# GLA loop: a third gate buffer, an earlier signal for the value halves, and a later place for the output finish

A Trainium2 kernel in raw Bass, reviewed for correctness before it was run.

## The reference

~~~python
import math
import jax, jax.numpy as jnp
from jax import lax
import numpy as np
D_MODEL = 1024
BATCH = 1
SEQ = 1024
DEPTH = 1
CHUNK = 64
Q_BLOCK = 128
D_MIX = D_MODEL
GLA_WIDTH = D_MIX // 2
GLA_HEADS = 4
GLA_DV = GLA_WIDTH // GLA_HEADS
GLA_DK = GLA_DV // 2
GLA_LOWRANK = 16
GLA_TAU = 16.0
DIFF_WIDTH = D_MIX - GLA_WIDTH
DIFF_HEADS = 4
DIFF_DV = DIFF_WIDTH // DIFF_HEADS
DIFF_DQK = DIFF_DV // 2
ROPE_DIM = DIFF_DQK // 4
ROPE_THETA = 500000.0
MEM_LEN = 256
CROSS_HEADS = 4
CROSS_DH = D_MODEL // CROSS_HEADS
EPS = 1e-6
GLA_QK = GLA_HEADS * GLA_DK
DIFF_QK = DIFF_HEADS * 2 * DIFF_DQK
IN_SPLITS = (GLA_QK, GLA_QK, GLA_WIDTH, GLA_WIDTH, GLA_LOWRANK,
             DIFF_QK, DIFF_QK, DIFF_WIDTH, DIFF_WIDTH)
D_IN = 2 * GLA_QK + 2 * GLA_WIDTH + GLA_LOWRANK + 2 * DIFF_QK + 2 * DIFF_WIDTH
kernel_name = "hybrid_gla_diffattn_parallel_heads"
def rmsnorm(x, w):
    xf = x.astype(jnp.float32)
    y = xf * lax.rsqrt(jnp.mean(xf * xf, axis=-1, keepdims=True) + EPS)
    return (y * w.astype(jnp.float32)).astype(x.dtype)
def head_rmsnorm(o, w):
    o = o.astype(jnp.float32)
    return o * lax.rsqrt(jnp.mean(o * o, axis=-1, keepdims=True) + EPS) * w.astype(jnp.float32)
def split_cols(proj):
    outs, start = [], 0
    for width in IN_SPLITS:
        outs.append(proj[..., start:start + width])
        start += width
    return outs
def rope_tables(positions):
    pos = positions.astype(jnp.float32)
    inv_freq = ROPE_THETA ** (-(jnp.arange(0, ROPE_DIM, 2, dtype=jnp.float32) / ROPE_DIM))
    ang = pos[..., None] * inv_freq
    cos = jnp.concatenate([jnp.cos(ang), jnp.cos(ang)], axis=-1)
    sin = jnp.concatenate([jnp.sin(ang), jnp.sin(ang)], axis=-1)
    return cos, sin
def partial_rope(t, cos, sin):
    t = t.astype(jnp.float32)
    rot, rest = t[..., :ROPE_DIM], t[..., ROPE_DIM:]
    half = ROPE_DIM // 2
    r1, r2 = rot[..., :half], rot[..., half:]
    c = cos[:, :, None, None, :]
    s = sin[:, :, None, None, :]
    rotated = rot * c + jnp.concatenate([-r2, r1], axis=-1) * s
    return jnp.concatenate([rotated, rest], axis=-1)
def gla_chunked(q, k, v, g):
    B, S = q.shape[0], q.shape[1]
    N = S // CHUNK
    def to_chunks(t):
        return t.astype(jnp.float32).reshape(B, N, CHUNK, GLA_HEADS, -1).transpose(0, 3, 1, 2, 4)
    q, k, v, g = to_chunks(q), to_chunks(k), to_chunks(v), to_chunks(g)
    q = q * (GLA_DK ** -0.5)
    G = jnp.cumsum(g, axis=3)
    q_dec = q * jnp.exp(G)
    k_inv = k * jnp.exp(-G)
    causal = jnp.tril(jnp.ones((CHUNK, CHUNK), dtype=bool))
    scores = jnp.einsum('bhncd,bhnsd->bhncs', q_dec, k_inv)
    scores = jnp.where(causal, scores, 0.0)
    o_intra = jnp.einsum('bhncs,bhnse->bhnce', scores, v)
    G_last = G[:, :, :, -1:, :]
    kv_chunk = jnp.einsum('bhncd,bhnce->bhnde', k * jnp.exp(G_last - G), v)
    decay = jnp.exp(G_last[:, :, :, 0, :])
    def step(state, inp):
        dec, kv = inp
        return dec[..., None] * state + kv, state
    init = jnp.zeros((B, GLA_HEADS, GLA_DK, GLA_DV), jnp.float32)
    _, states = lax.scan(step, init, (decay.transpose(2, 0, 1, 3), kv_chunk.transpose(2, 0, 1, 3, 4)))
    states = states.transpose(1, 2, 0, 3, 4)
    o_inter = jnp.einsum('bhncd,bhnde->bhnce', q_dec, states)
    o = o_intra + o_inter
    return o.transpose(0, 2, 3, 1, 4).reshape(B, S, GLA_HEADS, GLA_DV)
def diff_attention(q, k, v, lam):
    B, S = q.shape[0], q.shape[1]
    NB = S // Q_BLOCK
    qh = q.astype(jnp.float32).transpose(0, 2, 3, 1, 4)
    kh = k.astype(jnp.float32).transpose(0, 2, 3, 1, 4)
    vh = v.astype(jnp.float32).transpose(0, 2, 1, 3)
    key_chunk = jnp.arange(S) // CHUNK
    q_blocks = qh.reshape(B, DIFF_HEADS, 2, NB, Q_BLOCK, DIFF_DQK).transpose(3, 0, 1, 2, 4, 5)
    scale = DIFF_DQK ** -0.5
    def one_block(args):
        qb, bi = args
        qpos = bi * Q_BLOCK + jnp.arange(Q_BLOCK)
        allowed = key_chunk[None, :] <= (qpos // CHUNK)[:, None]
        s = jnp.einsum('bhmqd,bhmkd->bhmqk', qb, kh) * scale
        s = jnp.where(allowed, s, -jnp.inf)
        p = jax.nn.softmax(s, axis=-1)
        a = p[:, :, 0] - lam * p[:, :, 1]
        return jnp.einsum('bhqk,bhke->bhqe', a, vh)
    o = lax.map(one_block, (q_blocks, jnp.arange(NB)))
    return o.transpose(1, 0, 3, 2, 4).reshape(B, S, DIFF_HEADS, DIFF_DV)
def cross_attention(h, mem_n, w_q, w_kv, w_o):
    B, S, _ = h.shape
    M = mem_n.shape[1]
    q = (h @ w_q).reshape(B, S, CROSS_HEADS, CROSS_DH)
    kv = mem_n @ w_kv
    k = kv[..., :D_MODEL].reshape(B, M, CROSS_HEADS, CROSS_DH)
    v = kv[..., D_MODEL:].reshape(B, M, CROSS_HEADS, CROSS_DH)
    s = jnp.einsum('bqhd,bkhd->bhqk', q, k).astype(jnp.float32) * (CROSS_DH ** -0.5)
    p = jax.nn.softmax(s, axis=-1).astype(v.dtype)
    o = jnp.einsum('bhqk,bkhd->bqhd', p, v).reshape(B, S, D_MODEL)
    return o @ w_o
def setup_inputs(seed: int = 0) -> dict:
    key = jax.random.key(seed)
    ks = jax.random.split(key, 24)
    f32 = jnp.float32
    nrm = lambda k, shape, scale: jax.random.normal(k, shape, f32) * scale
    x = jax.random.normal(ks[0], (BATCH, SEQ, D_MODEL), f32)
    mem = jax.random.normal(ks[1], (BATCH, MEM_LEN, D_MODEL), f32)
    start = jax.random.randint(ks[2], (BATCH, 1), 0, 1024, dtype=jnp.int32)
    positions = (start + jnp.arange(SEQ, dtype=jnp.int32)[None, :]).astype(jnp.int32)
    return {
        "x": x,
        "mem": mem,
        "positions": positions,
        "norm_mix_w": 1.0 + nrm(ks[3], (DEPTH, D_MODEL), 0.02),
        "w_in": nrm(ks[4], (DEPTH, D_MODEL, D_IN), D_MODEL ** -0.5),
        "w_alpha2": nrm(ks[5], (DEPTH, GLA_LOWRANK, GLA_QK), GLA_LOWRANK ** -0.5),
        "b_alpha2": nrm(ks[6], (DEPTH, GLA_QK), 0.1),
        "gla_norm_w": 1.0 + nrm(ks[7], (DEPTH, GLA_DV), 0.02),
        "lam_q1": nrm(ks[8], (DEPTH, DIFF_DQK), 0.1),
        "lam_k1": nrm(ks[9], (DEPTH, DIFF_DQK), 0.1),
        "lam_q2": nrm(ks[10], (DEPTH, DIFF_DQK), 0.1),
        "lam_k2": nrm(ks[11], (DEPTH, DIFF_DQK), 0.1),
        "diff_norm_w": 1.0 + nrm(ks[12], (DEPTH, DIFF_DV), 0.02),
        "w_out": nrm(ks[13], (DEPTH, D_MIX, D_MODEL), D_MIX ** -0.5),
        "norm_cross_w": 1.0 + nrm(ks[14], (DEPTH, D_MODEL), 0.02),
        "norm_mem_w": 1.0 + nrm(ks[15], (DEPTH, D_MODEL), 0.02),
        "w_cq": nrm(ks[16], (DEPTH, D_MODEL, D_MODEL), D_MODEL ** -0.5),
        "w_ckv": nrm(ks[17], (DEPTH, D_MODEL, 2 * D_MODEL), D_MODEL ** -0.5),
        "w_co": nrm(ks[18], (DEPTH, D_MODEL, D_MODEL), D_MODEL ** -0.5),
        "final_norm_w": 1.0 + nrm(ks[19], (D_MODEL,), 0.02),
    }
def reference(x, mem, positions, norm_mix_w, w_in, w_alpha2, b_alpha2, gla_norm_w,
              lam_q1, lam_k1, lam_q2, lam_k2, diff_norm_w, w_out,
              norm_cross_w, norm_mem_w, w_cq, w_ckv, w_co, final_norm_w):
    B, S, _ = x.shape
    f32 = jnp.float32
    cos, sin = rope_tables(positions)
    for l in range(DEPTH):
        h = rmsnorm(x, norm_mix_w[l])
        proj = h @ w_in[l]
        gq, gk, gv, ggate, ga, dq, dk, dv, dgate = split_cols(proj)
        g_logit = (ga @ w_alpha2[l] + b_alpha2[l]).astype(f32)
        g = jax.nn.log_sigmoid(g_logit) / GLA_TAU
        o_gla = gla_chunked(gq.reshape(B, S, GLA_HEADS, GLA_DK),
                            gk.reshape(B, S, GLA_HEADS, GLA_DK),
                            gv.reshape(B, S, GLA_HEADS, GLA_DV),
                            g.reshape(B, S, GLA_HEADS, GLA_DK))
        o_gla = head_rmsnorm(o_gla, gla_norm_w[l]) * jax.nn.silu(
            ggate.astype(f32).reshape(B, S, GLA_HEADS, GLA_DV))
        lam_init = 0.8 - 0.6 * math.exp(-0.3 * l)
        lam = (jnp.exp(jnp.sum(lam_q1[l].astype(f32) * lam_k1[l].astype(f32)))
               - jnp.exp(jnp.sum(lam_q2[l].astype(f32) * lam_k2[l].astype(f32))) + lam_init)
        q = partial_rope(dq.reshape(B, S, DIFF_HEADS, 2, DIFF_DQK), cos, sin)
        k = partial_rope(dk.reshape(B, S, DIFF_HEADS, 2, DIFF_DQK), cos, sin)
        o_diff = diff_attention(q, k, dv.reshape(B, S, DIFF_HEADS, DIFF_DV), lam)
        o_diff = head_rmsnorm(o_diff, diff_norm_w[l]) * (1.0 - lam_init) * jax.nn.silu(
            dgate.astype(f32).reshape(B, S, DIFF_HEADS, DIFF_DV))
        mixed = jnp.concatenate([o_gla.reshape(B, S, GLA_WIDTH),
                                 o_diff.reshape(B, S, DIFF_WIDTH)], axis=-1).astype(x.dtype)
        x = x + mixed @ w_out[l]
        hc = rmsnorm(x, norm_cross_w[l])
        mem_n = rmsnorm(mem, norm_mem_w[l])
        x = x + cross_attention(hc, mem_n, w_cq[l], w_ckv[l], w_co[l])
    return rmsnorm(x, final_norm_w)
_drawn_inputs = setup_inputs
def setup_inputs(seed=0):
    import zlib
    import numpy as np
    out = dict(_drawn_inputs(seed))
    spreads = {}
    factors = {'norm_mix_w': 3.011,
     'b_alpha2': 3.294,
     'gla_norm_w': 7.163,
     'lam_k1': 8.0,
     'lam_q2': 8.0,
     'diff_norm_w': 8.0,
     'norm_cross_w': 8.0,
     'norm_mem_w': 8.0,
     'final_norm_w': 2.838}
    for name, (base, spread) in spreads.items():
        noise = np.random.default_rng([zlib.crc32(name.encode()), seed]).standard_normal(out[name].shape)
        drawn = base * np.exp(spread * noise) if base else spread * noise
        out[name] = __import__('jax').numpy.asarray(drawn.astype(out[name].dtype))
    for name, factor in factors.items():
        out[name] = (out[name] * factor).astype(out[name].dtype)
    return out
~~~

## The kernel before

This version passed the check below.

Parts that the change does not touch are left out, as marked.

~~~python
import math
from contextlib import ExitStack
import numpy as np
from concourse import mybir
F32 = mybir.dt.float32
F32R = mybir.dt.float32r
BF16 = mybir.dt.bfloat16
I32 = mybir.dt.int32
U32 = mybir.dt.uint32
ALU = mybir.AluOpType
ACT = mybir.ActivationFunctionType
AX = mybir.AxisListType
P = 128
S, D, M = 1024, 1024, 256
TT, KT, MT = S // P, D // P, M // P
EPS = 1e-6
CH = 64
GH, GDK, GDV, RANK = 4, 64, 128, 16
DH_N, DQK, DV = 4, 64, 128
XH, XD = 4, 256
ROPE, THETA = 16, 500000.0
LAM_INIT = 0.8 - 0.6 * math.exp(0.0)
NPAIR = GH // 2
NCH = S // CH
GLA_STEPS, DIFF_STEPS = NPAIR * TT, DH_N * TT
NEG = -1e30
C_GQ, C_GK, C_GV, C_GG, C_GA, C_DQ = 0, 256, 512, 1024, 1536, 1552
WC = 512
NW = 13
NRAW = 4
NSTAGE = 4
NV = 11
GROUPS = [("gqk",)] + [("gla", p) for p in range(NPAIR)] + [("diff", h) for h in range(DH_N)]
GROUPS += [("ck", 0), ("ck", 1), ("cv", 0), ("cv", 1)] + [("x", p) for p in range(7)]
GROUPS += [("cq", 0), ("cq", 1), ("cq", 0), ("cq", 1)] + [("y", p) for p in range(7)]
NK = [KT // 2 if kind in ("x", "y") else KT for kind, *_ in GROUPS]
W0 = [sum(NK[:g]) for g in range(len(NK) + 1)]
GROUP_AT = [g for g, n in enumerate(NK) for _ in range(n)]
X_GROUP = GROUPS.index(("x", 0))
X_W0, X_END = W0[X_GROUP], W0[X_GROUP + 7]
Y_GROUP = GROUPS.index(("y", 0))
SUM_SLOT = (X_W0 + 11) % NW
OUT_SUMS = ((0, 2), (2, 3), (0, 2, 3), (0, 1, 2, 3))
PRODUCT_WEIGHTS = {"x": ("b0", "s2", "s1", "s3", "s0", "b3", "b1"), "y": ("b0", "b1", "s2", "s1", "s3", "s0", "b3")}
OUT_ADDENDS = [(which, n) for n in range(4) for which in range(4) if n < len(OUT_SUMS[which])]
# ... lines 46 to 60 left out
SLOT, SLOT_BEFORE = weight_slots()
PROJ_SPLIT = [GLA_STEPS + n for n in (1, 2, 3, 4, TT + 4, 2 * TT + 4, 3 * TT + 4)]
SIDE_BANK = [GLA_STEPS + n for n in (1, 3, TT + 4, 2 * TT + 4, 3 * TT + 4)]
def group_stages():
    use = [[("G0", n, k) for n in range(2) for k in range(KT)]]
    use += [[("proj", p * TT + t) for t in range(TT)] for p in range(NPAIR)]
    use += [[("proj", GLA_STEPS + h * TT + t) for t in range(TT)] for h in range(DH_N)]
    use += [[("K", 4 * g + c) for c in range(4)] for g in range(2)]
    use += [[("V", g, m) for m in range(MT)] for g in range(2)]
# ... lines 70 to 73 left out
def stages():
# ... lines 75 to 83 left out
    plan += [*normed(4), ("w", 3), *normed(5), ("const2",), ("ga", 0)]
    plan += [("G0", 0, 0), *normed(6), ("G0", 0, 1), ("z", 0), ("w", 4), *normed(7), ("gate", 0), *tr(4)]
    plan += [("w", 5), ("G0", 0, 2), *tr(5), ("w", 6), ("gsum", 0), ("G0", 0, 3), *tr(6), ("w", 7), ("G0", 0, 4), *tr(7)]
    plan += [("gexp", 0), ("G0", 0, 5), ("gdec", 0), ("w", 8), ("G0", 0, 6), ("w", 9), ("G0", 0, 7), ("w", 10)]
    plan += [("G0e", 0, c) for c in range(4)]
    plan += [("ga", 1), *normed(TT), ("w", 11), ("G0", 1, 0), ("z", 1), ("w", 12), ("ang",), ("gate", 1), ("G0", 1, 1)]
    plan += [*normed(TT + 1), ("G0", 1, 2), *tr(TT), ("w", 13), ("gsum", 1), ("G0", 1, 3), ("w", 14)]
    plan += [("G0", 1, 4), *tr(TT + 1), ("gexp", 1), ("w", 15), ("gdec", 1), ("G0", 1, 5), ("glaprep",), ("qk", 0)]
    plan += [("G0", 1, 6), ("kdT", 0), ("G0", 1, 7), ("sin",)] + [("G0e", 1, c) for c in range(4)]
    plan.extend([("rope",), ("proj", 0), ("gmul", 0)])
    for s in range(GLA_STEPS):
        plan.append(("scp", s))
        if s:
            plan.append(("ovar", s - 1))
        plan.extend([("sc", s), ("kv", s)])
        if s + 1 < GLA_STEPS:
            plan.extend([("qk", s + 1), ("kdT", s + 1)])
        passed = [("ofin", s - 1)] if s else []
        if s + 1 < GLA_STEPS:
            plan.extend([*passed, ("proj", s + 1), ("gmul", s + 1), ("o", s)])
        else:
            plan.extend([*passed, ("proj", s + 1), ("o", s)])
    plan.extend([("ovar", GLA_STEPS - 1), ("proja", GLA_STEPS + 1), ("TQK", 0), ("proj", GLA_STEPS + 1)])
    plan.append(("ofin", GLA_STEPS - 1))
    def turned_maps(i):
        return [("T", i, g) for g in range(i % TT // 4 + 1)]
    def turned_tile(n):
        more = [("loadm", (n + 2) % TT, (n + 2) // TT)] if n + 2 < 2 * TT else []
        return [("MT", n % TT, n // TT), *more]
    last = DIFF_STEPS - 1
    n_turned = 0
    plan.extend([("S", 0), ("max", 0), ("E", 0), ("comb", 0)])
    plan.extend([("proja", GLA_STEPS + 2), ("TQK", 1), ("proj", GLA_STEPS + 2)])
    for i in range(last):
        plan.append(("S", i + 1))
# ... lines 119 to 129 left out
        if i + 3 < DIFF_STEPS:
            if i + 3 > DIFF_STEPS - TT and not split:
                plan.append(("proja", GLA_STEPS + i + 3))
                plan.extend(turned_tile(n_turned))
                n_turned += 1
            plan.append(("proj", GLA_STEPS + i + 3))
            if i + 3 > DIFF_STEPS - TT and split:
                plan.extend(turned_tile(n_turned))
# ... lines 138 to 259 left out
def with_weights(plan):
    use = group_stages()
    place = {stage: n for n, stage in enumerate(plan)}
    def behind(stage):
        n = place[stage]
        if stage[0] == "proj" and stage[1] > GLA_STEPS:
            while plan[n][0] != "E":
                n += 1
# ... lines 268 to 326 left out
PLAN = with_weights(stages())
SEEN = {}
NTH = {}
# ... lines 330 to 340 left out
TQK_BANK = [1, 7] + [7 if i % TT < 4 else 1 for i in range(DIFF_STEPS - 2)]
TR = rings({"T", "MT", "HT", "PT"})
TURN_ACT = rings({"T", "HT", "PT"})
SPLIT_X = rings({"xa"})
SUMMED = {stage: n for n, stage in enumerate(
# ... lines 346 to 350 left out
RELOADS = [stage for stage in PLAN if stage[0] == "MT"]
RELOAD = {stage: n for n, stage in enumerate(RELOADS)}
PJ = rings({"K", "V", "X", "Q", "O", "Y"})
PJ_BANKS = (0, 2, 3, 1)
GROUP_OF = {stage: g for g, use in enumerate(group_stages()) for stage in use}
FIRST_USE = {use[0] for use in group_stages()}
LAST_USE = {use[-1] for use in group_stages()}
SPLIT = rings({"Ke", "V", "Qe"})
MIXED = rings({"O"})
SPLIT_Y = rings({"ya"})
SUMMED_Y = {stage: n for n, stage in enumerate(
# ... lines 362 to 381 left out
LATE_BANK, LATE_BEFORE = late_banks()
# ... lines 383 to 395 left out
EVICTED = evictions()
PROJ_DONE = own_signals({"proj"})
LATE_DONE = own_signals({"K", "V", "X", "Q", "O", "Y"})
# ... lines 399 to 401 left out
def state_no(s, n):
    return s // TT * (NCH - 1) + n
def wait(eng, sem, value):
    if value > 0:
        eng.wait_ge(sem, value)
def build(nc, a, out):
    with ExitStack() as ctx:
        def sb(name, shape, dt=F32, stack=ctx):
            return stack.enter_context(nc.sbuf_tensor(name, shape, dt))
        def sem(name):
            return ctx.enter_context(nc.semaphore(name))
        bank0 = ctx.enter_context(nc.psum_tensor("bank0", [P, 512], F32))
        bank1 = ctx.enter_context(nc.psum_tensor("bank1", [P, 512], F32))
        wide = ctx.enter_context(nc.psum_tensor("banks2to5", [P, 4, 512], F32))
        last2 = ctx.enter_context(nc.psum_tensor("banks6to7", [P, 2, 512], F32))
        banks = [bank0[:, :], bank1[:, :]] + [wide[:, j, :] for j in range(4)] + [last2[:, j, :] for j in range(2)]
        rows = ExitStack()
        mixT = sb("mixT", [P, KT, S], F32, rows)
# ... lines 420 to 449 left out
        var_o = sb("var_o", [P, 2, 2])
        rs_o = sb("rs_o", [P, 2, 2])
        decay = sb("decay", [P, NPAIR, NCH])
        rot_c = sb("rot_c", [P, 4, ROPE])
# ... lines 454 to 466 left out
        memT_lo = sb("memT_lo", [P, KT, M], F32R, part1)
        gate = sb("gate", [P, 512], F32, part1)
        mix_out = sb("mix_out", [P, 512], F32, part1)
        tanh_g = sb("tanh_g", [P, 256], F32, part1)
        o_f = sb("o_f", [P, 2, 2, P], F32, part1)
        pv_f = sb("pv_f", [P, 2, P], F32, part1)
        zone_z = ExitStack()
# ... lines 474 to 481 left out
        stage_in = sb("stage_in", [P, NSTAGE, D], F32, zone_a)
        g_u = sb("g_u", [P, NPAIR, 512], F32, zone_a)
        g_l = sb("g_l", [P, NPAIR, 512], F32, zone_a)
        g_keep = sb("g_keep", [P, 512], F32, zone_a)
        ga_raw = sb("ga_raw", [P, KT, RANK], F32, zone_a)
        ga_both = sb("ga_both", [P, KT, 3, 2 * RANK], F32R, zone_a)
        gaT = sb("gaT", [6 * RANK, 512], F32R, zone_a)
        wa2 = sb("wa2", [6 * RANK, GH * GDK], F32, zone_a)
        wa2_parts = sb("wa2_parts", [6 * RANK, GH * GDK], F32R, zone_a)
        vec_rows = sb("vec_rows", [28, P], F32, zone_a)
        pos_i = sb("pos_i", [TT, P], I32, zone_a)
        pos_rows = sb("pos_rows", [TT, P], F32, zone_a)
        zone_a.close()
        dv2 = sb("dv2", [P, NV, 2, P], F32R, part1)
        qk_tok = sb("qk_tok", [P, 2, 4, DQK], F32, part1)
        zone_b = ExitStack()
        q_hi = sb("q_hi", [P, 2, 4, CH], F32R, zone_b)
        q_lo = sb("q_lo", [P, 2, 4, CH], F32R, zone_b)
        k_hi = sb("k_hi", [P, 2, P], F32R, zone_b)
        k_lo = sb("k_lo", [P, 2, P], F32R, zone_b)
        ke_hi = sb("ke_hi", [P, 2, P], F32R, zone_b)
        ke_lo = sb("ke_lo", [P, 2, P], F32R, zone_b)
        v2 = sb("v2", [P, 2, 2, 256], F32R, zone_b)
        sc_f = sb("sc_f", [P, 2, P], F32, zone_b)
        sc_hi = sb("sc_hi", [P, 2, P], F32R, zone_b)
        sc_lo = sb("sc_lo", [P, 2, P], F32R, zone_b)
        state = sb("state", [P, 2, 256], F32, zone_b)
        st2 = sb("st2", [P, 4, 2, 256], F32R, zone_b)
        pos_f = sb("pos_f", [P, TT], F32, zone_b)
        ang = sb("ang", [P, TT, ROPE // 2], F32, zone_b)
        ang_k = sb("ang_k", [P, TT, ROPE // 2], I32, zone_b)
# ... lines 513 to 543 left out
        mixed = nc.dram_tensor("mixed", (S, D), F32, kind="Internal").ap()
        out_sums = {"x": nc.dram_tensor("out_sums", (4, KT // 2, P, WC), F32, kind="Internal").ap(),
                    "y": nc.dram_tensor("late_sums", (4, KT // 2, P, WC), F32, kind="Internal").ap()}
# ... lines 547 to 562 left out
        dve_step = sem("dve_step")
        act_step = sem("act_step")
        sq_sum, var_ok, rs_ok, scaled = sem("in_squares"), sem("in_var"), sem("in_rsqrt"), sem("in_scaled")
        ga_pool = sem("gate_weights_split")
        tr_pe, tr_act, tr_dve = sem("inT_pe"), sem("inT_hi"), sem("inT_lo")
        w_act, w_dve, w_used = sem("w_hi_ready"), sem("w_lo_ready"), sem("w_used")
        ga_pe, ga_dve = sem("gaT_pe"), sem("gaT_copied")
        z_pe, z_act, ls_act, gG_dve, gD_dve, ge_act, ge_dve = (sem(n) for n in (
            "gate_logits_pe", "gate_logits_read", "log_term_ready", "gate_cumsum", "gate_to_end",
            "gate_exps", "gate_decay"))
        g0_pe, g0_dve = sem("gqk_pe"), sem("gqk_done")
        prep_dve = sem("gla_zeros")
        qk_act, qk_dve = sem("gla_qk_hi"), sem("gla_qk_lo")
        kd_pe, kd_act, kd_dve = sem("kendT_pe"), sem("kendT_hi"), sem("kendT_lo")
        pj_pe, pj_act, pj_dve = sem("proj_pe"), sem("proj_act"), sem("proj_dve")
        v_dve = sem("gla_values_ready")
        sc_pe, sc_cp, sc_act, sc_dve = sem("gla_scores_pe"), sem("gla_masked"), sem("gla_scores_hi"), sem("gla_scores_lo")
        kv_pe, st_dve, st_act, stl_dve = sem("gla_kv_pe"), sem("state_ready"), sem("state_hi"), sem("state_lo")
        o_pe, o_sum, o_act, o_dve, o_pool, of_dve = (sem(n) for n in (
            "gla_out_pe", "gla_out_summed", "gla_out_squares", "gla_out_var", "gla_out_rsqrt", "gla_out_done"))
        ring_pe, ring_act, ring_dve = sem("turned_pe"), sem("turned_hi"), sem("turned_lo")
        tq_pe, tq_act, tq_dve = sem("diff_qkT_pe"), sem("diff_qkT_hi"), sem("diff_qkT_lo")
        s_pe, s_max, s_act, s_dve = sem("scores_pe"), sem("scores_max"), sem("scores_exp"), sem("maps_combined")
        pv_pe, pv_sum, pv_act, pv_dve, pv_pool, pf_dve = (sem(n) for n in (
            "pv_pe", "pv_summed", "pv_squares", "pv_var", "pv_rsqrt", "pv_done"))
        pr_pe, pr_act, pr_dve = sem("late_proj_pe"), sem("late_proj_hi"), sem("late_proj_done")
        d_sum = {"x": [sem(f"out_weights_added{j}") for j in range(4)],
                 "y": [sem(f"late_weights_added{j}") for j in range(4)]}
        kept_act, ya_act, ya_dve = sem("mixed_values_kept"), sem("late_operand_hi"), sem("late_operand_lo")
        y_copy, y_dve, y_sum = sem("late_product_copied"), sem("late_product_added"), sem("late_operand_sums")
        ys_dve = sem("late_left_rows_added")
# ... lines 594 to 703 left out
            return (actT_hi[:, 4 * kk:4 * kk + 4, c], actT_lo[:, 4 * kk:4 * kk + 4, c],
                    ps.rearrange("p (j c) -> p j c", j=4))
        def query_keys(i):
            c = cols(i % TT)
            return qkT_hi[:, :, c], qkT_lo[:, :, c], banks[TQK_BANK[i]][:, 0:256].rearrange("p (j c) -> p j c", j=2)
        def late_job(stage):
            kind, *w = stage
            ps = banks[LATE_BANK[stage]]
            if kind == "K":
                return ck_hi[:, w[0], :], ck_lo[:, w[0], :], ps[:, 0:M], None
            if kind == "V":
                c = slice(WC * w[0], WC * w[0] + WC)
                return cv_hi[:, w[1], c], cv_lo[:, w[1], c], ps, None
            if kind == "Q":
                return cq_hi[:, w[2], :], cq_lo[:, w[2], :], ps, XD ** -0.5
        def proj_bank(s):
            return banks[5] if s in SIDE_BANK else bank0[:, :]
        def matmuls_done(stage):
            if stage in LAST_USE:
                return w_used, W0[GROUP_OF[stage] + 1]
            if stage[0] == "proj":
                return pj_pe, PROJ_DONE[stage]
            return pr_pe, LATE_DONE[stage]
        def row_ready(t):
            if t < TT // 2:
                return xl_dve, t + 1
            return pr_dve, EVICTED[("X", 6, t - TT // 2)]
        block = ctx.enter_context(nc.Block())
        @block.sync
        def _(sp):
            def load_input(t):
# ... lines 735 to 768 left out
            for stage in PLAN:
# ... lines 770 to 780 left out
                elif kind == "ofin":
                    s = w[0]
                    p, t = divmod(s, TT)
                    sp.wait_ge(of_dve, at("ofin", s))
                    sp.dma_start(mixed[cols(t), 256 * p:256 * p + 256],
                                 mix_out[:, 256 * (s % 2):256 * (s % 2) + 256]).then_inc(d_mixg[s % 2], 16)
                elif kind == "pvfin":
                    i = w[0]
                    h, t = divmod(i, TT)
                    sp.wait_ge(pf_dve, at("pvfin", i))
                    sp.dma_start(mixed[cols(t), GH * GDV + P * h:GH * GDV + P * h + P],
                                 mix_out[:, P * (i % 4):P * (i % 4) + P]).then_inc(d_mixd[i % 4], 16)
                elif kind == "loadx":
                    if w[0] == 4:
# ... lines 795 to 807 left out
        def _(pool):
# ... lines 809 to 821 left out
            for stage in PLAN:
# ... lines 823 to 847 left out
                elif kind == "o":
                    j = w[0] % 2
                    rsqrt(rs_o[:, j, :], var_o[:, j, :], 2, o_dve, at("o", w[0]), o_pool)
                    if w[0] < len(OUT_ADDENDS):
                        which, n = OUT_ADDENDS[w[0]]
# ... lines 853 to 856 left out
                elif kind == "PV":
                    j = w[0] % 2
                    rsqrt(rs_o[:, j, 0:1], var_o[:, j, 0:1], 1, pv_dve, at("PV", w[0]), pv_pool)
                    if w[0] % 2 == 0 and w[0] // 2 < len(OUT_ADDENDS):
                        which, n = OUT_ADDENDS[w[0] // 2]
# ... lines 862 to 911 left out
        def _(act):
# ... lines 913 to 918 left out
            def square(src, total, sem_done, value):
# ... lines 920 to 923 left out
                squared.append((sem_done, value))
            def copy(dst, src, scale=1.0):
                return act.activation(dst, src, ACT.Copy, scale=scale)
            for stage in PLAN:
# ... lines 928 to 936 left out
                elif kind == "tr":
                    hi, _ = input_dest(*w)
                    act.wait_ge(tr_pe, at(*stage))
                    ps = input_bank(*w).rearrange("p (j c) -> p j c", j=4)
                    copy(hi, ps).then_inc(tr_act, 1)
                elif kind == "w":
                    n = w[0]
                    act.wait_ge(d_raw[n % NRAW], 16 * (n // NRAW + 1))
                    wait(act, w_used, SLOT_BEFORE[n] + 1)
                    if n == 0:
                        act.wait_ge(vec_dve, 1)
# ... lines 948 to 950 left out
                    _, scale = weight_tile(n)
                    copy(w_hi[:, SLOT[n], :], w_raw[:, n % NRAW, :],
                         1.0 if scale is None else scale).then_inc(w_act, 1)
                elif kind == "gate":
                    n = w[0]
                    act.wait_ge(z_pe, at("z", n))
# ... lines 957 to 973 left out
                elif kind == "qk":
# ... lines 975 to 980 left out
                    if s >= 2:
                        act.wait_ge(o_pe, at("o", s - 2))
                    copy(q_hi[:, s % 2, 0:4:3, :], q_dec[:, p, cols(t)].rearrange("p (j c) -> p j c", j=2))
                    copy(k_hi[:, s % 2, :], k_inv[:, p, cols(t)]).then_inc(qk_act, 1)
                elif kind == "kdT":
                    s = w[0]
                    act.wait_ge(kd_pe, s + 1)
                    if s >= 2:
                        act.wait_ge(kv_pe, at("kv", s - 2))
                    copy(ke_hi[:, s % 2, :], bank1[:, 0:P]).then_inc(kd_act, 1)
                elif kind == "proj" and w[0] < GLA_STEPS:
                    s = w[0]
                    act.wait_ge(*matmuls_done(stage))
                    if s >= 2:
                        act.wait_ge(o_pe, at("o", s - 2))
                    copy(v2[:, s % 2, 0, :], bank0[:, 0:256])
                    if s:
                        act.wait_ge(pj_dve, s)
                    act.activation(tanh_g[:, :], bank0[:, 256:512], ACT.Tanh, scale=0.5).then_inc(pj_act, 1)
                elif kind == "sc":
                    s = w[0]
                    act.wait_ge(sc_cp, s + 1)
                    if s:
                        act.wait_ge(o_pe, at("o", s - 1))
                    copy(sc_hi[:, :, :], sc_f[:, :, :]).then_inc(sc_act, 1)
                elif kind == "kv":
                    s = w[0]
                    for n in new_states(s):
                        act.wait_ge(st_dve, state_no(s, n))
                        if s >= 2:
                            act.wait_ge(o_pe, at("o", s - 2))
                        copy(st2[:, n % 4, 0, :], state[:, n % 2, :]).then_inc(st_act, 1)
                elif kind == "o":
                    s = w[0]
                    act.wait_ge(o_sum, s + 1)
                    for hh in range(2):
                        square(o_f[:, s % 2, hh, :], sq_o[:, s % 2, hh:hh + 1], o_act, 2 * s + hh + 1)
                elif kind == "proj":
                    s = w[0]
                    i = s - GLA_STEPS
                    ps = proj_bank(s)
                    act.wait_ge(*matmuls_done(stage))
                    wait(act, tq_pe, i - 1)
                    copy(qk_tok[:, i % 2, :, ROPE:DQK],
                         ps[:, 0:256].rearrange("p (j c) -> p j c", j=4)[:, :, ROPE:DQK])
                    wait(act, pv_pe, i - NV + TT)
                    copy(dv2[:, i % NV, 0, :], ps[:, 256:384])
                    act.wait_ge(pj_dve, s)
                    act.activation(tanh_g[:, 0:P], ps[:, 384:512], ACT.Tanh, scale=0.5).then_inc(pj_act, 1)
                elif kind == "TQK":
                    i = w[0]
                    act.wait_ge(tq_pe, i + 1)
                    if i == 0:
                        act.wait_ge(qk_dve, GLA_STEPS)
                        act.wait_ge(kd_pe, GLA_STEPS)
                    wait(act, s_pe, i)
                    hi, _, ps = query_keys(i)
                    copy(hi, ps).then_inc(tq_act, 1)
                elif kind == "X" and w[0] == 0:
                    act.wait_ge(*matmuls_done(stage))
                    act.wait_ge(w_used, X_W0)
                    copy(partial(w[1]), banks[LATE_BANK[stage]]).then_inc(pr_copy, 1)
                elif kind == "MT":
                    t, kk = w
                    _, _, ps = ring_job(stage)
                    act.wait_ge(ring_pe, TR[stage] + 1)
                    act.wait_ge(dve_c, 4)
                    act.wait_ge(*matmuls_done(("proj", GLA_STEPS + DIFF_STEPS - TT + t)))
                    copy(mixT[:, 4 * kk:4 * kk + 4, cols(t)], ps,
                         (scale_neg if (t < TT // 2) != kk else scale_out)[:, kk:kk + 1]).then_inc(ring_raw, 1)
                elif kind == "xa":
# ... lines 1052 to 1058 left out
                    src, hi, _ = operand(p, t)
                    copy(hi, src).then_inc(xa_act, 1)
                elif kind in ("T", "HT", "PT"):
                    act.wait_ge(ring_pe, TR[stage] + 1)
                    if stage == ("T", 0, 0):
                        act.wait_ge(of_dve, GLA_STEPS)
                    elif kind == "T":
                        act.wait_ge(pv_pe, w[0])
# ... lines 1067 to 1077 left out
                    hi, _, ps = ring_job(stage)
                    copy(hi, ps).then_inc(ring_act, 1)
                elif kind == "E":
                    i = w[0]
# ... lines 1082 to 1097 left out
                elif kind == "O":
# ... lines 1099 to 1102 left out
                    rows = (mixT, mixT_sum)[half]
                    copy(rows[:, 2 * h + d, 4 * P:8 * P], banks[LATE_BANK[stage]],
                         -1.0 if half != h // 2 else 1.0).then_inc(kept_act, 1)
                elif kind == "ya":
# ... lines 1107 to 1120 left out
                    src, hi, _ = late_operand(p, t)
                    copy(hi, src).then_inc(ya_act, 1)
                elif kind == "yc":
                    act.wait_ge(*matmuls_done(("Y", 0, w[0])))
                    act.wait_ge(x_pe, at("SC", 1, XH - 1))
                    copy(late_part[:, w[0], :], banks[LATE_BANK[("Y", 0, w[0])]]).then_inc(y_copy, 1)
                elif kind in ("Ke", "V", "Qe"):
                    job = (kind[0], *w) if kind in ("Ke", "Qe") else stage
# ... lines 1129 to 1134 left out
                    hi, _, ps, scale = late_job(job)
                    copy(hi, ps, 1.0 if scale is None else scale).then_inc(pr_act, 1)
                elif kind == "nsq":
                    t = w[0]
# ... lines 1139 to 1180 left out
                elif kind == "end":
# ... lines 1182 to 1184 left out
                    left = x_res[:, t, 0:WC]
                    copy(left, left, rs_x[:, TT + t:TT + t + 1]).then_inc(fo_act, 1)
                    act.wait_ge(fo_act, t - 1)
                    act.dma_start(out[0, cols(t), 0:WC], left).then_inc(d_out, 16)
        @block.vector
        def _(dve):
# ... lines 1191 to 1199 left out
            for stage in PLAN:
# ... lines 1201 to 1281 left out
                elif kind == "gsum":
# ... lines 1283 to 1291 left out
                    G = g_l[:, :, :].rearrange("p a (j c) -> p (a j) c", c=CH)
# ... lines 1293 to 1325 left out
                    dve.memset(sc_f[:, :, :], 0.0).then_inc(prep_dve, 1)
                    dve.wait_ge(prep_dve, 1)
                elif kind == "qk":
                    s = w[0]
                    p, t = divmod(s, TT)
                    dve.wait_ge(qk_act, s + 1)
                    lo_part(q_lo[:, s % 2, 0:4:3, :], q_dec[:, p, cols(t)].rearrange("p (j c) -> p j c", j=2),
                            q_hi[:, s % 2, 0:4:3, :])
                    lo_part(k_lo[:, s % 2, :], k_inv[:, p, cols(t)], k_hi[:, s % 2, :]).then_inc(qk_dve, 1)
                elif kind == "kdT":
                    s = w[0]
                    dve.wait_ge(kd_act, s + 1)
                    lo_part(ke_lo[:, s % 2, :], bank1[:, 0:P], ke_hi[:, s % 2, :]).then_inc(kd_dve, 1)
                elif kind == "proj" and w[0] < GLA_STEPS:
                    s = w[0]
                    dve.wait_ge(pj_act, s + 1)
                    lo_part(v2[:, s % 2, 1, :], bank0[:, 0:256], v2[:, s % 2, 0, :]).then_inc(v_dve, 1)
                elif kind == "gmul":
                    s = w[0]
                    wait(dve, of_dve, s - 1)
                    dve.scalar_tensor_tensor(gate[:, 256 * (s % 2):256 * (s % 2) + 256], tanh_g[:, :], 1.0,
                                             bank0[:, 256:512], ALU.add, ALU.mult).then_inc(pj_dve, 1)
                elif kind == "scp":
                    s = w[0]
                    dve.wait_ge(sc_pe, s + 1)
                    for hh in range(2):
                        last = dve.copy_predicated(sc_f[:, hh, :], gla_mask[:, :].bitcast(U32),
                                                   banks[2 + hh][:, 0:P])
                    last.then_inc(sc_cp, 1)
                elif kind == "sc":
                    s = w[0]
                    dve.wait_ge(sc_act, s + 1)
                    lo_part(sc_lo[:, :, :], sc_f[:, :, :], sc_hi[:, :, :]).then_inc(sc_dve, 1)
                elif kind == "kv":
                    s = w[0]
                    p, t = divmod(s, TT)
                    dve.wait_ge(kv_pe, s + 1)
                    for n in new_states(s):
                        kv = banks[4 + (n - 1) % 2][:, 0:256]
                        no = state_no(s, n)
                        wait(dve, st_dve, no - 1 if n > 1 else 0)
                        if n == 1:
                            dve.tensor_copy(state[:, 1, :], kv).then_inc(st_dve, 1)
# ... lines 1369 to 1375 left out
                elif kind == "o":
                    s = w[0]
                    dve.wait_ge(o_pe, at("o", s))
                    halves = last2[:, :, 0:2 * P].rearrange("p h (a c) -> p h c a", a=2)
                    dve.tensor_reduce(o_f[:, s % 2, :, :], halves, AX.X, ALU.add).then_inc(o_sum, 1)
                elif kind == "ovar":
                    s = w[0]
                    dve.wait_ge(o_act, 2 * s + 2)
                    dve.tensor_scalar(var_o[:, s % 2, :], sq_o[:, s % 2, :], 1.0 / GDV, EPS,
                                      ALU.mult, ALU.add).then_inc(o_dve, 1)
                elif kind == "ofin":
                    s = w[0]
                    j = s % 2
                    dve.wait_ge(o_pool, s + 1)
                    if s >= 2:
                        dve.wait_ge(d_mixg[j], 16 * (s // 2))
                    for hh in range(2):
                        c = slice(256 * j + P * hh, 256 * j + P * hh + P)
                        last = dve.scalar_tensor_tensor(mix_out[:, c], o_f[:, j, hh, :],
                                                        rs_o[:, j, hh:hh + 1], gate[:, c], ALU.mult, ALU.mult)
                    last.then_inc(of_dve, 1)
                elif kind == "proj":
                    s = w[0]
                    i = s - GLA_STEPS
                    t = i % TT
                    if i == 0:
                        dve.wait_ge(dve_c, 3)
                    dve.wait_ge(pj_act, s + 1)
                    whole = proj_bank(s)
                    lo_part(dv2[:, i % NV, 1, :], whole[:, 256:384], dv2[:, i % NV, 0, :])
                    dve.wait_ge(of_dve, GLA_STEPS - (i < 2))
                    wait(dve, pf_dve, i - 3)
                    dve.scalar_tensor_tensor(gate[:, P * (i % 4):P * (i % 4) + P], tanh_g[:, 0:P], 1.0,
                                             whole[:, 384:512], ALU.add, ALU.mult)
                    ps = whole[:, 0:256].rearrange("p (j c) -> p j c", j=4)
                    rot = qk_tok[:, i % 2, :, 0:ROPE]
                    h = ROPE // 2
                    cs, sn = (x[:, t, :].unsqueeze(1).to_broadcast([P, 4, ROPE]) for x in (rope_c, rope_s))
                    wait(dve, tq_pe, i - 1)
                    dve.tensor_tensor(rot_s[:, :, 0:h], ps[:, :, h:ROPE], sn[:, :, 0:h], ALU.mult)
                    dve.tensor_tensor(rot_s[:, :, h:ROPE], ps[:, :, 0:h], sn[:, :, h:ROPE], ALU.mult)
# ... lines 1417 to 1480 left out
                elif kind == "pvfin":
# ... lines 1482 to 1487 left out
                    c = slice(P * (i % 4), P * (i % 4) + P)
                    dve.scalar_tensor_tensor(mix_out[:, c], pv_f[:, i % 2, :], rs_o[:, i % 2, 0:1], gate[:, c],
                                             ALU.mult, ALU.mult).then_inc(pf_dve, 1)
                elif kind in ("Ke", "V", "Qe"):
# ... lines 1492 to 1647 left out
        def _(pe):
# ... lines 1649 to 1690 left out
            def turned_out(n):
                mixed_tiles = sum(stage[0] == "MT" for stage in list(TR)[:n])
                wait(pe, ring_dve, n - mixed_tiles)
                if mixed_tiles > kept[0]:
                    kept[0] = mixed_tiles
# ... lines 1696 to 1709 left out
            for stage in PLAN:
# ... lines 1711 to 1721 left out
                elif kind == "tr":
                    t, kk = w
                    pe.wait_ge(scaled, at("scale", t))
                    wait(pe, tr_dve, at(*stage) - 4)
                    if t % 2 and t > 3:
                        pe.wait_ge(z_act, 1 + (t > TT))
# ... lines 1728 to 1731 left out
                elif kind == "ga":
                    n = w[0]
                    pe.wait_ge(ga_pool, 3)
                    pe.wait_ge(tr_dve, at("tr", 4 * n + 3, 1))
                    wait(pe, z_act, n)
                    c = slice(512 * n, 512 * n + 512)
                    for k in range(KT):
# ... lines 1739 to 1759 left out
                elif kind == "G0":
# ... lines 1761 to 1767 left out
                    for c in range(4):
                        if k == 0:
                            wait(pe, g0_dve, 4 * n + c - 3)
                        last = mm3(banks[4 + c][:, 256 * half:512], w_hi[:, k, cols(c)], w_lo[:, k, cols(c)],
                                   actT_hi[:, k, t], actT_lo[:, k, t], k == 0 and not half, k == KT - 1)
# ... lines 1773 to 1776 left out
                elif kind == "kdT":
                    s = w[0]
                    p, t = divmod(s, TT)
                    if s == 0:
                        pe.wait_ge(g0_dve, 4)
                        pe.wait_ge(tr_dve, at("tr", TT, 1))
                    wait(pe, kd_dve, s)
                    pe.transpose(bank1[:, 0:P], k_end[:, p, cols(t)], ident[:, :]).then_inc(kd_pe, 1)
                elif kind == "proj":
                    s = w[0]
                    if ("proja", s) not in NTH:
                        wait(pe, pj_dve, s)
                    if s == 0:
                        pe.wait_ge(tr_dve, at("tr", TT + 1, 1))
# ... lines 1791 to 1794 left out
                elif kind == "proja":
                    s = w[0]
                    wait(pe, pj_dve, s - 1 if s in PROJ_SPLIT else s)
                    if s == GLA_STEPS + 1:
                        pe.wait_ge(st_dve, state_no(GLA_STEPS - 1, NCH - 1))
                    project(("proj", s), proj_bank(s), activations(cols(s % TT)),
                            lambda k, slot: (w_hi[:, slot, :], w_lo[:, slot, :]), 0, KT // 2)
                elif kind == "sc":
                    s = w[0]
                    pe.wait_ge(qk_dve, s + 1)
                    wait(pe, sc_cp, s)
                    if s == 0:
                        pe.wait_ge(z_act, 2)
# ... lines 1808 to 1815 left out
                elif kind == "kv":
                    s = w[0]
                    j = s % 2
                    pe.wait_ge(kd_dve, s + 1)
                    pe.wait_ge(v_dve, s + 1)
                    wait(pe, st_dve, state_no(s - 1, new_states(s - 1)[-1]) if s else 0)
                    if s == 0:
                        pe.wait_ge(g0_dve, 8)
# ... lines 1824 to 1830 left out
                elif kind == "o":
# ... lines 1832 to 1835 left out
                    pe.wait_ge(stl_dve, state_no(s, 2 * t + 1))
                    wait(pe, o_sum, s)
                    if s == 0:
                        pe.wait_ge(g0_dve, 8)
# ... lines 1840 to 1859 left out
                elif kind == "TQK":
                    i = w[0]
                    pe.wait_ge(pj_dve, GLA_STEPS + i + 1)
                    wait(pe, tq_dve, i)
                    if TQK_BANK[i] == 1:
                        wait(pe, pv_sum, i - 2)
                    elif i >= 2:
                        turned_out(TR[("T", i - 2, 0)])
# ... lines 1868 to 1875 left out
                elif kind == "S":
# ... lines 1877 to 1879 left out
                    pe.wait_ge(tq_dve, i + 1)
                    wait(pe, s_act, i)
                    if i == 0:
                        pe.wait_ge(dve_c, 1)
# ... lines 1884 to 1906 left out
                elif kind == "PV":
                    i = w[0]
                    t = i % TT
                    pe.wait_ge(ring_dve, TURN_ACT[("T", i, t // 4)] + 1)
                    wait(pe, pv_sum, i)
                    pe.wait_ge(tq_dve, min(i + 3, DIFF_STEPS))
                    for b in range(t + 1):
# ... lines 1914 to 1968 left out
                elif kind == "SC":
                    half, h = w
                    pe.wait_ge(pr_dve, EVICTED[("Q", half, h, 1)])
                    wait(pe, x_act, at(*stage) - 1)
                    for t in range(4):
                        for d in range(2):
# ... lines 1975 to 2007 left out
NAMES = ["x", "mem", "positions", "norm_mix_w", "w_in", "w_alpha2", "b_alpha2", "gla_norm_w", "lam_q1", "lam_k1",
         "lam_q2", "lam_k2", "diff_norm_w", "w_out", "norm_cross_w", "norm_mem_w", "w_cq", "w_ckv", "w_co",
         "final_norm_w"]
def kernel(**inputs):
# ... lines 2012 to 2015 left out
    for name in NAMES:
        array = np.ascontiguousarray(inputs[name])
        arrays[f"in_{name}"] = array
        args[name] = nc.dram_tensor(f"in_{name}", array.shape, mybir.dt.from_np(array.dtype),
                                    kind="ExternalInput").ap()
    out = nc.dram_tensor("out", (1, S, D), F32, kind="ExternalOutput").ap()
# ... lines 2022 to 2025 left out
~~~

## The change

The change shortens the critical path of the gated-linear-attention steps. The gate product gets a third buffer, borrowed from the half of `qk_tok` that is idle until the differential-attention phase, so `gmul` need only wait for the finish of three steps earlier and `ofin` can move behind the next projection. A new semaphore `v_act` fires as soon as the high part of the values is copied. The Vector engine can then form the low part, and release the kv matmuls, without waiting for the tanh of the gate.

~~~diff
--- before.py
+++ after.py
@@ -99,9 +99,9 @@
         if s + 1 < GLA_STEPS:
             plan.extend([("qk", s + 1), ("kdT", s + 1)])
         passed = [("ofin", s - 1)] if s else []
         if s + 1 < GLA_STEPS:
-            plan.extend([*passed, ("proj", s + 1), ("gmul", s + 1), ("o", s)])
+            plan.extend([("proj", s + 1), ("gmul", s + 1), *passed, ("o", s)])
         else:
             plan.extend([*passed, ("proj", s + 1), ("o", s)])
     plan.extend([("ovar", GLA_STEPS - 1), ("proja", GLA_STEPS + 1), ("TQK", 0), ("proj", GLA_STEPS + 1)])
     plan.append(("ofin", GLA_STEPS - 1))
@@ -493,8 +493,9 @@
         pos_rows = sb("pos_rows", [TT, P], F32, zone_a)
         zone_a.close()
         dv2 = sb("dv2", [P, NV, 2, P], F32R, part1)
         qk_tok = sb("qk_tok", [P, 2, 4, DQK], F32, part1)
+        gate3 = qk_tok[:, 1, :, :].rearrange("p j c -> p (j c)")
         zone_b = ExitStack()
         q_hi = sb("q_hi", [P, 2, 4, CH], F32R, zone_b)
         q_lo = sb("q_lo", [P, 2, 4, CH], F32R, zone_b)
         k_hi = sb("k_hi", [P, 2, P], F32R, zone_b)
@@ -574,9 +575,9 @@
         prep_dve = sem("gla_zeros")
         qk_act, qk_dve = sem("gla_qk_hi"), sem("gla_qk_lo")
         kd_pe, kd_act, kd_dve = sem("kendT_pe"), sem("kendT_hi"), sem("kendT_lo")
         pj_pe, pj_act, pj_dve = sem("proj_pe"), sem("proj_act"), sem("proj_dve")
-        v_dve = sem("gla_values_ready")
+        v_act, v_dve = sem("gla_values_hi"), sem("gla_values_ready")
         sc_pe, sc_cp, sc_act, sc_dve = sem("gla_scores_pe"), sem("gla_masked"), sem("gla_scores_hi"), sem("gla_scores_lo")
         kv_pe, st_dve, st_act, stl_dve = sem("gla_kv_pe"), sem("state_ready"), sem("state_hi"), sem("state_lo")
         o_pe, o_sum, o_act, o_dve, o_pool, of_dve = (sem(n) for n in (
             "gla_out_pe", "gla_out_summed", "gla_out_squares", "gla_out_var", "gla_out_rsqrt", "gla_out_done"))
@@ -715,8 +716,10 @@
                 c = slice(WC * w[0], WC * w[0] + WC)
                 return cv_hi[:, w[1], c], cv_lo[:, w[1], c], ps, None
             if kind == "Q":
                 return cq_hi[:, w[2], :], cq_lo[:, w[2], :], ps, XD ** -0.5
+        def gla_gate(s):
+            return gate3 if (s + 1) % 3 == 2 else gate[:, 256 * ((s + 1) % 3):256 * ((s + 1) % 3) + 256]
         def proj_bank(s):
             return banks[5] if s in SIDE_BANK else bank0[:, :]
         def matmuls_done(stage):
             if stage in LAST_USE:
@@ -992,9 +995,9 @@
                     s = w[0]
                     act.wait_ge(*matmuls_done(stage))
                     if s >= 2:
                         act.wait_ge(o_pe, at("o", s - 2))
-                    copy(v2[:, s % 2, 0, :], bank0[:, 0:256])
+                    copy(v2[:, s % 2, 0, :], bank0[:, 0:256]).then_inc(v_act, 1)
                     if s:
                         act.wait_ge(pj_dve, s)
                     act.activation(tanh_g[:, :], bank0[:, 256:512], ACT.Tanh, scale=0.5).then_inc(pj_act, 1)
                 elif kind == "sc":
@@ -1020,8 +1023,10 @@
                     i = s - GLA_STEPS
                     ps = proj_bank(s)
                     act.wait_ge(*matmuls_done(stage))
                     wait(act, tq_pe, i - 1)
+                    if i == 1:
+                        act.wait_ge(of_dve, GLA_STEPS - 2)
                     copy(qk_tok[:, i % 2, :, ROPE:DQK],
                          ps[:, 0:256].rearrange("p (j c) -> p j c", j=4)[:, :, ROPE:DQK])
                     wait(act, pv_pe, i - NV + TT)
                     copy(dv2[:, i % NV, 0, :], ps[:, 256:384])
@@ -1337,14 +1342,15 @@
                     dve.wait_ge(kd_act, s + 1)
                     lo_part(ke_lo[:, s % 2, :], bank1[:, 0:P], ke_hi[:, s % 2, :]).then_inc(kd_dve, 1)
                 elif kind == "proj" and w[0] < GLA_STEPS:
                     s = w[0]
-                    dve.wait_ge(pj_act, s + 1)
+                    dve.wait_ge(v_act, s + 1)
                     lo_part(v2[:, s % 2, 1, :], bank0[:, 0:256], v2[:, s % 2, 0, :]).then_inc(v_dve, 1)
                 elif kind == "gmul":
                     s = w[0]
-                    wait(dve, of_dve, s - 1)
-                    dve.scalar_tensor_tensor(gate[:, 256 * (s % 2):256 * (s % 2) + 256], tanh_g[:, :], 1.0,
+                    wait(dve, of_dve, s - 2)
+                    dve.wait_ge(pj_act, s + 1)
+                    dve.scalar_tensor_tensor(gla_gate(s), tanh_g[:, :], 1.0,
                                              bank0[:, 256:512], ALU.add, ALU.mult).then_inc(pj_dve, 1)
                 elif kind == "scp":
                     s = w[0]
                     dve.wait_ge(sc_pe, s + 1)
@@ -1390,10 +1396,10 @@
                     if s >= 2:
                         dve.wait_ge(d_mixg[j], 16 * (s // 2))
                     for hh in range(2):
                         c = slice(256 * j + P * hh, 256 * j + P * hh + P)
-                        last = dve.scalar_tensor_tensor(mix_out[:, c], o_f[:, j, hh, :],
-                                                        rs_o[:, j, hh:hh + 1], gate[:, c], ALU.mult, ALU.mult)
+                        last = dve.scalar_tensor_tensor(mix_out[:, c], o_f[:, j, hh, :], rs_o[:, j, hh:hh + 1],
+                                                        gla_gate(s)[:, cols(hh)], ALU.mult, ALU.mult)
                     last.then_inc(of_dve, 1)
                 elif kind == "proj":
                     s = w[0]
                     i = s - GLA_STEPS
~~~

## The check

The check is the build for the chip, then a run in the instruction-level simulator with its race detector on. The run must end, and the outputs must be finite and agree with the reference within bounds. The ways it can end:

A. it passes
B. a data race: two accesses to the same memory (SBUF, PSUM or DRAM) that nothing orders, a PSUM bank conflict among them
C. a semaphore race: a wait that different increments can meet, or an increment or clear that is not ordered with a wait and can change what the wait sees
D. deadlock or hang: instructions wait on each other for ever, whether the build finds the cycle, the simulator stops, or the run times out
E. NaN or inf turns up in an output or on the way
F. wrong values: finite, but they differ from the reference by more than the check allows
G. a read of memory that was never written or still holds another tile's data, or an access out of bounds
H. the build refuses the kernel: no space, an operand or instruction that the hardware rules do not allow, or a check of the builder such as low-precision accumulation
I. the chip stops the program with an error

## The review, before the run

**Bank 0 during `proj(s)`, s < 16 (least trusted).** PE fills bank 0, with values in columns 0:256 and gate logits in 256:512.
- ScalarE runs `copy(v2[:, s % 2, 0, :], bank0[:, 0:256]).then_inc(v_act, 1)`, then the Tanh, which reads `bank0[:, 256:512]`.
- Before, VectorE waited `pj_act >= s + 1`, which fires after the Tanh, so its `lo_part` read of bank 0 followed both ScalarE reads.
- Now it waits only `v_act >= s + 1`, then reads `bank0[:, 0:256]`.
- The one wait between copy and Tanh is `act.wait_ge(pj_dve, s)`. PE already waited for that value before `proj(s)`, so it is already met and holds nothing back.
- Tanh and `lo_part` are therefore unordered and start at about the same moment, on all 128 partitions of one bank, in all 16 steps.

The columns are disjoint and both accesses are reads, so no byte conflicts. The Trainium skill's PSUM page, however, says that two engines on the same bank and quadrant collide even when both read and even at different columns. The visible code elsewhere never does this: `kdT`, the differential `proj` and `TQK` finish ScalarE's read of a bank before VectorE's begins. `gmul` still waits on `pj_act`, but it comes after `lo_part`, too late to help.

**Gate buffers.** `gla_gate(s)` uses index (s+1)%3.
- Step s reuses the buffer of s-3. `wait(dve, of_dve, s - 2)` proves `ofin(s-3)` done: `gmul(4)` waits 2, so `ofin(1)` has released `gate3`. Safe.
- Steps 14 and 15 land in `gate[0:256]` and `gate[256:512]`, as before. The differential waits `GLA_STEPS - (i < 2)` therefore still fit.

**`gate3` on `qk_tok[:, 1]`.**
- Its last GLA user is s=13 (14%3=2). ScalarE at i=1 waits `of_dve >= 14`, which is `ofin(13)` done. VectorE at i=1 waits 15. Safe.
- `qk_tok` is allocated after `zone_a.close()`, so it may overlie `stage_in` or its neighbours, and its first write moves forward to `gmul(1)`. Those inputs were transposed and split, and VectorE waited on those results long before. This looks ordered, though some allocation lines are hidden.
- The view is 4*64 = 256 contiguous floats, written whole before it is read.

**`tanh_g`.** ScalarE waits `pj_dve >= s` before overwriting it, and `gmul` waits `pj_act >= s + 1` before reading it. Safe.

**`v2`.** ScalarE waits `o_pe` of s-2 before the copy. VectorE inherits that through `v_act`, and PE `kv` waits `v_dve`. Safe.

**`o_f`, `rs_o`.**
- `o(s)` overwrites what `ofin(s-2)` read. `gmul(s+1)` waits `of_dve >= s - 1`, exactly that finish. At s=15 the differential `proj` waits 15.
- Pool's rsqrt of s follows `ovar(s)`, which comes after that same wait. Safe.

**Counts and deadlock.**
- `v_act` has one producer, 16 increments, and waits of 1 to 16. `pj_act`, `pj_dve` and `of_dve` keep their counts.
- `ofin(s-1)` now sits behind `gmul(s+1)`, which needs only `ofin(s-2)`, issued one trip earlier. The ScalarE wait on 14 is met in trip 14. The DMA of `ofin` moves later, but every weight needed by `proj(s+1)` is still planned before it. No cycle found.

**PE overwriting bank 0.** `proj(s+1)` waits for `gmul(s)`, which follows both the Tanh and `lo_part`. Safe.

**Operands and numerics.** `scalar_tensor_tensor` has at most one PSUM tensor input. One more semaphore and no new SBUF are used. The arithmetic is unchanged.

The remaining doubt is whether the race detector counts two reads of one bank as a conflict. Its scope includes bank conflicts, and this overlap is the one ordering the change removes without replacing.

A 0.30, B 0.61, C 0.01, D 0.02, E 0.01, F 0.02, G 0.01, H 0.01, I 0.01
Forecast: B.

## The result

The version failed with a data race.

~~~text
PsumBankConflict: PSUM bank conflict (core 0): DVE READ(bank0) and the earlier Activation READ(bank0) both use PSUM bank 0, partitions 0-31, and nothing orders them: the earlier instruction is Activation instruction #69 and engine DVE is only synchronized with Activation instructions through #68. Two engines may not access one 2048-byte PSUM bank within the same 32-partition quadrant at the same time, reads included and whether or not their bytes overlap (here partitions 0-127 on Activation and 0-127 on DVE): the bank is one single-ported RAM per partition and the hardware does not arbitrate. On trn2 the NEFF runs to completion and NRT reports TRAINIUM_NC_ERROR_TYPE_PSUM_COLLISION (NRT_EXEC_COMPLETED_WITH_ERR, code 1004), a colliding read can return corrupted data and a colliding Activation or DVE write is mostly dropped; measured for every pairing of a PE write, an Activation read or write and a DVE read or write in one block, clean across quadrants and across banks. Order the two with a semaphore wait, or put them on different banks. (neuron-cc's scheduler fences such pairs, in a pass concourse does not run; Tile serializes the accesses to each PSUM bank.)
Prior Instruction I-980 : ACT Activation out=[dt.float32@tanh_g_set:[[256, 128], [1, 256]]] in=[dt.float32@bank0_set+256:[[512, 128], [1, 256]], 0, 0.5, 0] func=ActivationFunctionType.Tanh  update:S[proj_act]++1
Current Instruction I-3389 : DVE TensorTensor wait:S[gla_values_hi]>=1 out=[dt.float32r@v2_set+256:[[1024, 128], [1, 256]]] in=[dt.float32@bank0_set:[[512, 128], [1, 256]], dt.float32@v2_set:[[1024, 128], [1, 256]]] op=AluOpType.subtract  update:S[gla_values_ready]++1
~~~

## The repair

A later version passed the same check. Against the failing version:

~~~diff
--- before.py
+++ after.py
@@ -570,19 +570,19 @@
         ga_pe, ga_dve = sem("gaT_pe"), sem("gaT_copied")
         z_pe, z_act, ls_act, gG_dve, gD_dve, ge_act, ge_dve = (sem(n) for n in (
             "gate_logits_pe", "gate_logits_read", "log_term_ready", "gate_cumsum", "gate_to_end",
             "gate_exps", "gate_decay"))
         g0_pe, g0_dve = sem("gqk_pe"), sem("gqk_done")
         prep_dve = sem("gla_zeros")
         qk_act, qk_dve = sem("gla_qk_hi"), sem("gla_qk_lo")
         kd_pe, kd_act, kd_dve = sem("kendT_pe"), sem("kendT_hi"), sem("kendT_lo")
         pj_pe, pj_act, pj_dve = sem("proj_pe"), sem("proj_act"), sem("proj_dve")
-        v_act, v_dve = sem("gla_values_hi"), sem("gla_values_ready")
+        v_dve = sem("gla_values_ready")
         sc_pe, sc_cp, sc_act, sc_dve = sem("gla_scores_pe"), sem("gla_masked"), sem("gla_scores_hi"), sem("gla_scores_lo")
         kv_pe, st_dve, st_act, stl_dve = sem("gla_kv_pe"), sem("state_ready"), sem("state_hi"), sem("state_lo")
         o_pe, o_sum, o_act, o_dve, o_pool, of_dve = (sem(n) for n in (
             "gla_out_pe", "gla_out_summed", "gla_out_squares", "gla_out_var", "gla_out_rsqrt", "gla_out_done"))
         ring_pe, ring_act, ring_dve = sem("turned_pe"), sem("turned_hi"), sem("turned_lo")
         tq_pe, tq_act, tq_dve = sem("diff_qkT_pe"), sem("diff_qkT_hi"), sem("diff_qkT_lo")
         s_pe, s_max, s_act, s_dve = sem("scores_pe"), sem("scores_max"), sem("scores_exp"), sem("maps_combined")
         pv_pe, pv_sum, pv_act, pv_dve, pv_pool, pf_dve = (sem(n) for n in (
             "pv_pe", "pv_summed", "pv_squares", "pv_var", "pv_rsqrt", "pv_done"))
@@ -990,19 +990,19 @@
                     act.wait_ge(kd_pe, s + 1)
                     if s >= 2:
                         act.wait_ge(kv_pe, at("kv", s - 2))
                     copy(ke_hi[:, s % 2, :], bank1[:, 0:P]).then_inc(kd_act, 1)
                 elif kind == "proj" and w[0] < GLA_STEPS:
                     s = w[0]
                     act.wait_ge(*matmuls_done(stage))
                     if s >= 2:
                         act.wait_ge(o_pe, at("o", s - 2))
-                    copy(v2[:, s % 2, 0, :], bank0[:, 0:256]).then_inc(v_act, 1)
+                    copy(v2[:, s % 2, 0, :], bank0[:, 0:256])
                     if s:
                         act.wait_ge(pj_dve, s)
                     act.activation(tanh_g[:, :], bank0[:, 256:512], ACT.Tanh, scale=0.5).then_inc(pj_act, 1)
                 elif kind == "sc":
                     s = w[0]
                     act.wait_ge(sc_cp, s + 1)
                     if s:
                         act.wait_ge(o_pe, at("o", s - 1))
                     copy(sc_hi[:, :, :], sc_f[:, :, :]).then_inc(sc_act, 1)
@@ -1337,24 +1337,23 @@
                     lo_part(q_lo[:, s % 2, 0:4:3, :], q_dec[:, p, cols(t)].rearrange("p (j c) -> p j c", j=2),
                             q_hi[:, s % 2, 0:4:3, :])
                     lo_part(k_lo[:, s % 2, :], k_inv[:, p, cols(t)], k_hi[:, s % 2, :]).then_inc(qk_dve, 1)
                 elif kind == "kdT":
                     s = w[0]
                     dve.wait_ge(kd_act, s + 1)
                     lo_part(ke_lo[:, s % 2, :], bank1[:, 0:P], ke_hi[:, s % 2, :]).then_inc(kd_dve, 1)
                 elif kind == "proj" and w[0] < GLA_STEPS:
                     s = w[0]
-                    dve.wait_ge(v_act, s + 1)
+                    dve.wait_ge(pj_act, s + 1)
                     lo_part(v2[:, s % 2, 1, :], bank0[:, 0:256], v2[:, s % 2, 0, :]).then_inc(v_dve, 1)
                 elif kind == "gmul":
                     s = w[0]
                     wait(dve, of_dve, s - 2)
-                    dve.wait_ge(pj_act, s + 1)
                     dve.scalar_tensor_tensor(gla_gate(s), tanh_g[:, :], 1.0,
                                              bank0[:, 256:512], ALU.add, ALU.mult).then_inc(pj_dve, 1)
                 elif kind == "scp":
                     s = w[0]
                     dve.wait_ge(sc_pe, s + 1)
                     for hh in range(2):
                         last = dve.copy_predicated(sc_f[:, hh, :], gla_mask[:, :].bitcast(U32),
                                                    banks[2 + hh][:, 0:P])
                     last.then_inc(sc_cp, 1)
~~~

## Which parts matter

Each of these was run through the same check:

- only the part of the repair at lines 999 to 999 (from `copy(v2[:, s % 2, 0, :], bank0[:, 0:256]).then_inc(v_act, 1)`) of the failing version: deadlocked ("DeadlockException: Deadlock detected! / simulate(): machine quiescent with 26 timeline(s) still parked — deadlock: /   core 0 I-123: parked on SemWait { wait: SyncWait { sync_type: semaphore, id: 147, ant_name: Some("w_lo_ready"), wait_mode: sem_ge_imm, wait_value: Some(17), wait_reg: None }, receive_overhead_ns: 0 }")
- only the part of the repair at lines 1346 to 1346 (from `dve.wait_ge(v_act, s + 1)`) of the failing version: passed the check
- only the part of the repair at lines 1351 to 1351 (from `dve.wait_ge(pj_act, s + 1)`) of the failing version: failed with a data race, as before

## Why

**The fault.** One `proj(s)` stage with s < 16 fills bank 0 with values in columns 0:256 and gate logits in 256:512. ScalarE then reads the bank twice:

- `copy(v2[:, s % 2, 0, :], bank0[:, 0:256]).then_inc(v_act, 1)`
- `act.activation(tanh_g[:, :], bank0[:, 256:512], ACT.Tanh, scale=0.5).then_inc(pj_act, 1)`

Before the change VectorE waited on `pj_act`, the signal of the second read. The change made it wait on `dve.wait_ge(v_act, s + 1)`, the signal of the first. After that wait `lo_part` reads `bank0[:, 0:256]`, and nothing places this read before or after the Tanh.

**The message, counted out.** The current instruction waits `S[gla_values_hi]>=1`. That is s + 1 = 1, so the trip is s = 0. Its output, `v2_set+256`, is `v2[:, 0, 1, :]`, which agrees.

At s = 0 the guard `if s:` skips the wait between copy and Tanh, so the Tanh directly follows the copy in the code. VectorE is synchronized with ScalarE "only" through #68, and the Tanh is #69. That fits #68 being the copy, although the tool does not name #68. The byte ranges are disjoint and both accesses are reads. The conflict is over the bank: both use partitions 0-127 of bank 0.

The check stopped at this first pair. For later trips the same lines leave the same gap, because `act.wait_ge(pj_dve, s)` only looks back to `gmul(s - 1)`. No run shows those trips separately.

**What the repair does.** The runs of parts decide this.

- **`dve.wait_ge(pj_act, s + 1)` in VectorE's `proj` stage.** Alone it passes the check. The Tanh itself increments `pj_act`, so `lo_part` now starts after the Tanh has finished. This is a real ordering of the two bank accesses, not a silenced report. The price is the early start of `lo_part` that the change had introduced.
- **Removing `dve.wait_ge(pj_act, s + 1)` from `gmul`.** Alone it still fails with a data race as before. With the first line restored the wait is redundant, because VectorE has already made it in `proj`, earlier in its own stream. It is cleanup.
- **Removing `.then_inc(v_act, 1)` from the copy.** Alone it deadlocks. In ScalarE's block the copy no longer increments `v_act`. In VectorE's block, further down the file, `dve.wait_ge(v_act, s + 1)` still waits for it, so VectorE stops there at the first trip. This is a missing increment, not a cycle. The printed wait, on `w_lo_ready` at 17, looks like a consequence. The printed part of `stages()` places weights 3 to 15 before `("proj", 0)`, so the seventeenth low half, that of weight 16, is probably due after the blocked point; the lines that place it are left out. That VectorE produces that signal rests on the names `w_dve` and `w_lo_ready`, because the lines are left out.
- **Dropping `v_act` from the semaphore declarations.** This is cleanup once no line uses it. Alone: not run.

The third gate buffer, the borrowed half of `qk_tok`, the ScalarE wait `act.wait_ge(of_dve, GLA_STEPS - 2)` at i = 1 and the later `ofin` all remain in the version that passed. They have nothing to do with the fault.

**Not settled.** No run shows whether the early start could be kept by putting values and gate logits in different banks (not run). The evidence also does not say how far the two reads overlapped in simulated time, since the report rests on missing order.

## On a chip

It can do harm on a chip. The Trainium skill's page "PSUM — Partial Sum Buffer" and the tool message both say that a ScalarE read and a VectorE read on one bank and quadrant at the same time collide even at disjoint columns, that the run ends with status 1004, and that colliding reads can return wrong data, here in the low half of the values or the tanh of the gate. Whether the two reads really meet in each trip depends on timing, which nothing shown measures.

## The review in hindsight

The review named the exact pair, the letter and the mechanism. The deciding step was to list both ScalarE reads of bank 0 and ask which of them the new signal covers: "Tanh and `lo_part` are therefore unordered and start at about the same moment". It then did not stop at "The columns are disjoint and both accesses are reads, so no byte conflicts", but applied the rule per bank and quadrant.

It also checked the one wait that might have closed the gap, `act.wait_ge(pj_dve, s)`, and saw that it is already met. At s = 0, the trip the tool reported, that wait does not exist at all.

Its clearances of the gate buffers, `gate3` and the moved `ofin` are consistent with the repaired version, which keeps all three and passes.

The remaining doubt, "whether the race detector counts two reads of one bank as a conflict", left 0.30 on a pass. The rule it had just cited includes reads against reads, and the check's list names a PSUM bank conflict under B.

## What to carry to other kernels

When a wait is moved to an earlier signal so that one consumer can start sooner, list every access the old signal also covered, not only the producer of the data needed. In PSUM do this by bank and 32-partition quadrant: two reads by ScalarE and VectorE at different columns of one bank and quadrant still need an order between them. When backing such a change out, restore the wait before removing the increment: removing only the increment deadlocked here.
